# A change to a kernel

A Trainium2 kernel in raw Bass. Each change is traced through the code before it is run; then its result is given, and at the end why.

## The inputs

From the reference program:

~~~python
D_MODEL = 1024
BATCH = 1
SEQ = 512
DEPTH = 2
CHUNK = 64
HEAD_DIM = 64
ATTN_HEADS = 8
ATTN_KV_HEADS = 2
ATTN_GROUP = ATTN_HEADS // ATTN_KV_HEADS
WINDOW = 128
WINDOW_CHUNKS = WINDOW // CHUNK
HGRN_HEADS = 8
HGRN_K = 64
HGRN_V = 64
ATTN_WIDTH = ATTN_HEADS * HEAD_DIM
ATTN_KV_WIDTH = ATTN_KV_HEADS * HEAD_DIM
HGRN_KW = HGRN_HEADS * HGRN_K
HGRN_WIDTH = HGRN_HEADS * HGRN_V
MIX_WIDTH = ATTN_WIDTH + HGRN_WIDTH
IN_COLS = ATTN_WIDTH + 2 * ATTN_KV_WIDTH + 2 * HGRN_KW + 2 * HGRN_WIDTH
D_FF = 2816
REL_BUCKETS = 32
REL_MAX_DIST = 128
NORM_EPS = 1e-6
NEG_INF = -1e30
kernel_name = 'hymba_swa_sink_hgrn2_macaron_sandwich'
_drawn_inputs = setup_inputs
def setup_inputs(seed: int = 0) -> dict:
    key = jax.random.key(seed)
    ks = jax.random.split(key, 12)
    f32 = jnp.float32
    x = jax.random.normal(ks[0], (BATCH, SEQ, D_MODEL), f32)
    norm_gains = 1.0 + 0.05 * jax.random.normal(ks[1], (DEPTH, 6, D_MODEL), f32)
    w_ffn_in = jax.random.normal(ks[2], (DEPTH, 2, D_MODEL, 2 * D_FF), f32) * D_MODEL ** -0.5
    w_ffn_out = jax.random.normal(ks[3], (DEPTH, 2, D_FF, D_MODEL), f32) * D_FF ** -0.5
    w_in = jax.random.normal(ks[4], (DEPTH, D_MODEL, IN_COLS), f32) * D_MODEL ** -0.5
    w_out = jax.random.normal(ks[5], (DEPTH, MIX_WIDTH, D_MODEL), f32) * MIX_WIDTH ** -0.5
    attn_sinks = 0.5 * jax.random.normal(ks[6], (DEPTH, ATTN_HEADS), f32)
    attn_out_gain = 1.0 + 0.05 * jax.random.normal(ks[7], (DEPTH, ATTN_WIDTH), f32)
    rel_bias = 0.5 * jax.random.normal(ks[8], (REL_BUCKETS, ATTN_HEADS), f32)
    hgrn_lb_logits = 0.5 * jax.random.normal(ks[9], (DEPTH, HGRN_KW), f32)
    hgrn_norm_gain = 1.0 + 0.05 * jax.random.normal(ks[10], (DEPTH, HGRN_WIDTH), f32)
    return {'x': x, 'norm_gains': norm_gains, 'w_ffn_in': w_ffn_in, 'w_ffn_out': w_ffn_out,
            'w_in': w_in, 'w_out': w_out, 'attn_sinks': attn_sinks, 'attn_out_gain': attn_out_gain,
            'rel_bias': rel_bias, 'hgrn_lb_logits': hgrn_lb_logits, 'hgrn_norm_gain': hgrn_norm_gain}
def setup_inputs(seed=0):
    import zlib
    import numpy as np
    out = dict(_drawn_inputs(seed))
    spreads = {}
    factors = {'attn_sinks': 8.0}
    for name, (base, spread) in spreads.items():
        noise = np.random.default_rng([zlib.crc32(name.encode()), seed]).standard_normal(out[name].shape)
        drawn = base * np.exp(spread * noise) if base else spread * noise
        out[name] = __import__('jax').numpy.asarray(drawn.astype(out[name].dtype))
    for name, factor in factors.items():
        out[name] = (out[name] * factor).astype(out[name].dtype)
    return out
~~~

## The kernel

This version passes the check below. Parts that the changes do not touch are left out, as marked.

~~~python
from contextlib import ExitStack
import numpy as np
import concourse.bass as bass
from concourse import mybir
from concourse.alu_op_type import AluOpType as ALU
ACT = mybir.ActivationFunctionType
F32 = mybir.dt.float32
F32R = mybir.dt.float32r
U32 = mybir.dt.uint32
AX_X = mybir.AxisListType.X
P = 128
DEPTH, SEQ, D_MODEL, D_FF = 2, 512, 1024, 2816
HEADS, HEAD_DIM, CHUNK = 8, 64, 64
WINDOW = 2 * CHUNK
KT = D_MODEL // P
FT = D_FF // P
NT = HEADS // 2
BUCKETS, REL_MAX_DIST = 32, 128
NORM_EPS = 1e-6
# ... lines 20 to 28 stand in the diff
CW = TILES * P
DOWN_CHUNKS = -(-FT // TILES)
FFN_IN, FFN_OUT = 2 * FT, KT * DOWN_CHUNKS
KV_CHUNKS = 4
C_UP0 = 0
# ... lines 34 to 36 left out
C_GROUPS = C_GROUP0 + 4
C_OUT = C_GROUPS + 4 * NT
C_UP1 = C_OUT + KT
C_DOWN1 = C_UP1 + FFN_IN
LAYER_CHUNKS = C_DOWN1 + FFN_OUT
# ... lines 42 to 44 left out
J_KV = J_DOWN0 + KT
J_GROUP0 = J_KV + 2
J_GROUPS = J_GROUP0 + 4
# ... lines 48 to 50 left out
LAYER_JOBS = J_DOWN1 + KT
# ... lines 52 to 55 left out
P_GAIN, P_YA, P_YH, P_SINK, P_LB = 0, 6 * KT, 6 * KT + NT, 6 * KT + 2 * NT, 6 * KT + 3 * NT
P_COLS = P_LB + NT
def t5_bucket_one_hot():
# ... lines 59 to 63 left out
    return (bucket[None, :] == np.arange(BUCKETS)[:, None]).astype(np.float32)
def level_masks():
    out = np.zeros((P, NLEV, P // 2), np.uint32)
    key = np.arange(P)
    for n, m in enumerate(HALVES):
# ... lines 69 to 74 stand in the diff
            return scope.enter_context(nc.sbuf_tensor(name, shape, dt))
        def sem(name):
            return ctx.enter_context(nc.semaphore(name))
        X = sb("X", [P, KT, SEQ])
        HHI = sb("HHI", [P, KT, SEQ], F32R)
        HLO = sb("HLO", [P, KT, SEQ], F32R)
        RAW = sb("RAW", [P, RAW_SLOTS, CW])
        WHI = sb("WHI", [P, SPLIT_SLOTS, CW], F32R)
        WLO = sb("WLO", [P, SPLIT_SLOTS, CW], F32R)
        Y = sb("Y", [P, KT, SEQ])
# ... lines 85 to 87 left out
        SQ = sb("SQ", [P, SQ_SLOTS, SEQ])
        TMP = sb("TMP", [P, SEQ])
        UB = sb("UB", [P, SEQ])
        ones = sb("ones", [P, P])
        block_ones = sb("block_ones", [P, P])
        ident = sb("ident", [P, P])
# ... lines 94 to 100 stand in the diff
        lb = sb("lb", [P, 2 * NT])
        small = sb("small", [P, 3, 8])
        edec = sb("edec", [P, HCHUNKS])
        with ExitStack() as ffn_scope:
            UHI = sb("UHI", [P, FT, SEQ], F32R, ffn_scope)
# ... lines 106 to 109 left out
        KZ = sb("KZ", [P, NLEV, SEQ])
        QC = sb("QC", [P, NLEV, HCHUNKS, P // 2])
        SM = sb("SM", [P, 2, HCHUNKS, P])
        S = sb("S", [P, 8 * WINDOW + 8])
        PT = sb("PT", [P, 8, P])
        PROJ = sb("PROJ", [P, 4, SEQ])
        GATE = sb("GATE", [P, 4, SEQ])
        BC = sb("BC", [P, SEQ])
        KK = sb("KK", [P, SEQ])
        DD = sb("DD", [P, 4, SEQ])
        QB = sb("QB", [P, SEQ])
# ... lines 121 to 127 left out
        SIGF, SIGNF, SIGQ, LF = (GATE[:, n, :] for n in range(4))
        bank = [ctx.enter_context(nc.psum_tensor(f"bank{n}", [P, SEQ], F32)) for n in range(8)]
        rel_scratch = nc.dram_tensor("rel_scratch", (CHUNK * HEADS * RELS,), F32, kind="Internal").ap()
# ... lines 131 to 135 left out
        w_hi = sem("w_hi")
        w_split = sem("w_split")
        w_used = sem("w_used")
        proj_free = sem("proj_free")
        sq_done = sem("sq_done")
        sq_free = sem("sq_free")
        start_credit = sem("start_credit")
        const_dma = sem("const_dma")
# ... lines 144 to 168 left out
        pv_full = sem("pv_full")
        ya_ready = sem("ya_ready")
        sig_ready = sem("sig_ready")
        fg_ready = sem("fg_ready")
        lf_ready = sem("lf_ready")
        bc_ready = sem("bc_ready")
        edec_ready = sem("edec_ready")
        exponent = sem("exponent")
        decay = sem("decay")
        staged = sem("staged")
# ... lines 179 to 183 left out
        st_ready = sem("st_ready")
        lv_full = sem("lv_full")
        lv_used = sem("lv_used")
        o_full = sem("o_full")
        o_ready = sem("o_ready")
# ... lines 189 to 198 left out
        held = sem("held")
        block = ctx.enter_context(nc.Block())
        @block.sync
        def _(sp):
            sp.dma_start(par[:], params).then_inc(const_dma, 16)
            for half in range(2):
                dst = par[half * 64:half * 64 + 64, :, P_SINK:P_SINK + NT]
                src = sinks[:, half * NT:half * NT + NT].unsqueeze(0).to_broadcast([64, DEPTH, NT])
                sp.wait_ge(const_dma, 16 * (1 + half))
# ... lines 208 to 214 stand in the diff
            sp.wait_ge(setup, 3)
            sp.dma_start(rel_scratch.rearrange("(q c) -> q c", q=CHUNK), relT).then_inc(setup_dma, 16)
            sp.wait_ge(setup_dma, 16)
            for half in range(2):
                base = half * NT * RELS + CHUNK - 1
                src = bass.AP(tensor=rel_scratch.tensor, offset=base,
                              ap=[[HEADS * RELS - 1, CHUNK], [RELS, NT], [1, WINDOW]])
                sp.dma_start(bias[half * 64:half * 64 + 64, :, :], src).then_inc(setup_dma, 16)
            with sp.Fori(1, DEPTH * LAYER_CHUNKS // RAW_SLOTS) as i:
                for n in range(RAW_SLOTS):
                    sp.wait_ge(w_split, i * RAW_SLOTS + (n + 1))
                    sp.dma_start(RAW[:, n, :], stream[i * RAW_SLOTS + n]).then_inc(w_dma[n], 16)
            for k in range(KT):
                sp.wait_ge(x_ready, 8 * (3 * DEPTH) + k + 1)
                sp.dma_start(out[:, k, :], X[:, k, :]).then_inc(stored, 16)
            sp.wait_ge(stored, 16 * KT)
        @block.gpsimd
        def _(pool):
# ... lines 233 to 236 left out
            pool.drain()
            for h in range(2):
                pool.memset(block_ones[64 * h:64 * h + 64, 64 * h:64 * h + 64], 1.0)
                pool.drain()
            pool.affine_select(out=ident[:], in_=ident[:], compare_op=ALU.not_equal, fill=1.0, base=0,
                               pattern=[[-1, P]], channel_multiplier=1)
            pool.drain()
            pool.memset(small[:, 2, 0:1], 0.0).then_inc(w_split, RAW_SLOTS)
            pool.memset(small[:, 2, 1:2], 0.0).then_inc(w_used, SPLIT_SLOTS)
# ... lines 246 to 256 stand in the diff
                n = c % RAW_SLOTS
                assert per % RAW_SLOTS == 0
                act.wait_ge(w_dma[n], (L * (LAYER_CHUNKS // RAW_SLOTS) + i * (per // RAW_SLOTS) + (c // RAW_SLOTS + 1)) * 16)
                act.wait_ge(w_used, L * LAYER_CHUNKS + i * per + (c + 1))
                act.activation(WHI[:, n % 2, :], RAW[:, n, :], ACT.Copy).then_inc(w_hi, 1)
            def square(L, q, src):
                act.wait_ge(sq_free, L * LAYER_SQ + (q + 1))
                act.activation(SQ[:, q % 2, :], src, ACT.Square).then_inc(sq_done, 1)
            def rsqrt_mean(dst, src, count):
                act.activation(dst, src, ACT.Ln, scale=1.0 / count, bias=eps[:, 0:1])
                act.drain()
                return act.activation(dst, dst, ACT.Exp, scale=-0.5)
            def pre(L, s):
# ... lines 270 to 272 left out
                for k in range(KT):
                    act.wait_ge(x_ready, (L * 3 + s) * 8 + (k + 1))
                    act.activation(HHI[:, k, :], X[:, k, :], ACT.Copy, scale=gain[:, k:k + 1]).then_inc(h_hi, 1)
# ... lines 276 to 297 left out
            def ffn(L, s):
# ... lines 299 to 303 left out
                with act.Fori(0, FT // 2) as i:
                    for b in range(2):
# ... lines 306 to 309 left out
                        act.activation(TMP[:], TMP[:], ACT.Silu).then_inc(silu_ready, 1)
# ... lines 311 to 315 left out
            def mixer(L):
# ... lines 317 to 321 left out
                for half in range(2):
                    act.wait_ge(vwin_full, L * 2 + (half + 1))
                    act.activation(vwin[:, 4 * half:4 * half + 4, :].rearrange("p a b -> p (a b)"), bank[6 + half][:],
                                   ACT.Copy).then_inc(vwin_ready, 1)
                with act.Fori(0, NT) as t:
                    it = L * NT + t
# ... lines 328 to 384 stand in the diff
                for t in range(NT):
                    act.wait_ge(o_ready, (L + 1) * NT)
                    act.activation(DD[:, t, :], Y[:, NT + t, :], ACT.Square).then_inc(yh_sq, 1)
                for t in range(NT):
                    act.wait_ge(yh_sum, L * NT + (t + 1))
                    rsqrt_mean(DD[:, t, :], bank[YH_BANK[t]][:], HEAD_DIM).then_inc(yh_r, 1)
                act.preload_act_table_set("sigmoid_and_others")
                act.wait_ge(proj_free, L * LAYER_JOBS + (J_OUT + PROJ_BANKS))
                act.activation(GATE[:], G[:], ACT.Sigmoid).then_inc(g_sig, 1)
                for k in range(KT):
                    act.wait_ge(z_ready, L * KT + (k + 1))
                    act.activation(HHI[:, k, :], Y[:, k, :], ACT.Copy).then_inc(z_hi, 1)
# ... lines 397 to 400 left out
            act.activation(lbw[:, 2:4, :], lbw[:, 0:2, :], ACT.Exp).then_inc(setup_act, 1)
            with act.Fori(0, DEPTH) as L:
                split_hi(L, 0)
                split_hi(L, 1)
                ffn(L, 0)
                mixer(L)
# ... lines 407 to 416 stand in the diff
                    w = slice(at * P, at * P + P)
# ... lines 418 to 424 stand in the diff
            def total(src, b, squares, done, lhs=None):
                pe.wait_ge(*squares)
                pe.matmul(bank[b][:], (lhs or ones)[:], src, start=True, stop=True).then_inc(done, 1)
            def pre_total(L, s):
                total(SS[:], 4, (sq_free, L * LAYER_SQ + (Q_PRE[s] + KT + SQ_SLOTS)), pre_sum)
            def down(L, s, c0, j0, width, hi, lo, h=None):
                per = -(-width // TILES)
                for i in range(2):
                    for b in range(4):
                        bank_free(L, j0 + 4 * i + b)
                        for n in range(per):
                            tiles = [(k - n * TILES, k, k == 0, k == width - 1)
                                     for k in range(n * TILES, min(width, (n + 1) * TILES))]
                            first = h is not None and i == 0 and b == 0
                            chunk(L, c0 + (4 * i + b) * per + n, tiles, hi, lo, b,
                                  h_sem=h[0] if first else None, h_value=h[1] if first else None)
                total(SS[:], 4, (sq_free, L * LAYER_SQ + (Q_POST[s] + KT + SQ_SLOTS)), post_sum)
            def ffn(L, s):
                c0, j0, c1, j1 = ((C_UP0, J_UP0, C_DOWN0, J_DOWN0), None, (C_UP1, J_UP1, C_DOWN1, J_DOWN1))[s]
                h_value = (L * 3 + s) * 8
# ... lines 445 to 458 left out
            def mixer(L):
                for n in range(KV_CHUNKS):
# ... lines 461 to 463 left out
                    chunk(L, C_KV + n, ks, HHI, HLO, n // 2, h_sem=h_lo if n < 2 else None, h_value=(L * 3 + 1) * 8)
                    if n == 1:
                        pre_total(L, 1)
                for n in range(4):
                    bank_free(L, J_GROUP0 + n, back=2 if n < 2 else 4)
                    chunk(L, C_GROUP0 + n, FULL, HHI, HLO, n)
                pe.wait_ge(proj_free, L * LAYER_JOBS + (J_KV + 2 + PROJ_BANKS))
                for n in range(8):
                    ins = pe.transpose(bank[6 + n // 4][:, (n % 4) * P:(n % 4) * P + P], vT[:, CHUNK * n:CHUNK * n + P], ident[:])
                    if n % 4 == 3:
# ... lines 474 to 499 stand in the diff
                            rows = slice(64 * h, 64 * h + 64)
# ... lines 501 to 515 stand in the diff
                        for h in range(2):
                            rows = slice(64 * h, 64 * h + 64)
# ... lines 518 to 549 stand in the diff
                            dst = bank[6][rows, c * P:c * P + P]
                            ins = pe.matmul(dst, VTOK[:, c, rows], SM[:, h, c, :], start=True, stop=(c == 0))
                            if c > 0:
# ... lines 553 to 558 stand in the diff
                        pe.wait_ge(ya_r, L + 1)
                    total(DD[:, t, :], YH_BANK[t], (yh_sq, L * NT + (t + 1)), yh_sum, block_ones)
                down(L, 1, C_OUT, J_OUT, KT, HHI, HLO, (z_lo, L * 8))
            pe.wait_ge(const_ready, 1)
            pe.wait_ge(setup, 2)
# ... lines 564 to 572 left out
        def _(dve):
            def take(L, c, dst, src, i=0, per=0, jobs_r=True):
                dve.wait_ge(w_used, L * LAYER_CHUNKS + i * per + (c + 1 + SPLIT_SLOTS))
# ... lines 576 to 606 left out
            def ffn(L, s):
                c0, j0, c1, j1 = ((C_UP0, J_UP0, C_DOWN0, J_DOWN0), None, (C_UP1, J_UP1, C_DOWN1, J_DOWN1))[s]
                pre(L, s)
                with dve.Fori(0, FT // 2) as i:
                    for b in range(2):
# ... lines 612 to 617 left out
                        dve.tensor_tensor(UB[:], UB[:], TMP[:], ALU.mult).then_inc(u_ready, 1)
# ... lines 619 to 623 left out
            def mixer(L):
# ... lines 625 to 629 left out
                take(L, C_KV + 1, kT[:, CHUNK:], bank[0][:]).then_inc(proj_free, 1)
                take(L, C_KV + 3, vT[:, CHUNK:], bank[1][:]).then_inc(proj_free, 1)
                dve.memset(RP[:], 0.0)
                chunked = lambda a: a.rearrange("p (c j) -> p c j", c=HCHUNKS)
                with dve.Fori(0, NT) as t:
# ... lines 635 to 643 stand in the diff
                    for a, z, k0 in ((0, 1, CHUNK), (1, 4, 0), (4, 8, 0)):
                        src = bank[4 + a // 4][:].rearrange("p (n k) -> p n k", n=4)[:, a % 4:a % 4 + z - a, k0:]
                        dve.scalar_tensor_tensor(out=Slog[:, a:z, k0:], in0=src, scalar=HEAD_DIM ** -0.5,
                                                 in1=bias_t[:, :, k0:].to_broadcast([P, z - a, WINDOW - k0]),
                                                 op0=ALU.mult, op1=ALU.add)
                    dve.drain()
                    top = small[:, 0, :]
                    dve.tensor_reduce(top, Slog, AX_X, ALU.max)
                    dve.drain()
                    dve.tensor_scalar(top, top, sink, None, ALU.max)
                    dve.drain()
# ... lines 655 to 666 stand in the diff
                    dve.drain()
                    dve.tensor_tensor(total, total, Ssink, ALU.add)
                    dve.drain()
                    dve.reciprocal(inverse, total)
# ... lines 671 to 719 stand in the diff
                    dve.wait_ge(ds_full, it + 1)
                    dve.wait_ge(edec_ready, it + 1)
                    dve.tensor_copy(ST[:, 0, :], bank[7][:, 0:64])
                    for c in range(1, HCHUNKS - 1):
                        dve.drain()
# ... lines 725 to 753 stand in the diff
                    dve.wait_ge(z_hi, L * KT + (k + 1))
                    dve.tensor_tensor(HLO[:, k, :], Y[:, k, :], HHI[:, k, :], ALU.subtract).then_inc(z_lo, 1)
                dve.wait_ge(ya_r, L + 1)
                for k in range(NT):
                    dve.scalar_tensor_tensor(out=Y[:, k, :], in0=Y[:, k, :], scalar=cur[:, P_YA + k:P_YA + k + 1],
                                             in1=RP[:], op0=ALU.mult, op1=ALU.mult).then_inc(z_ready, 1)
# ... lines 760 to 764 left out
                for k in range(NT):
# ... lines 766 to 768 left out
                    dve.drain()
                    dve.tensor_tensor(Y[:, NT + k, :], Y[:, NT + k, :], G[:, k, :], ALU.mult).then_inc(z_ready, 1)
# ... lines 771 to 784 left out
            dve.drain()
            dve.reciprocal(lbw[:, 5, :], lbw[:, 4, :])
            dve.drain()
            dve.tensor_tensor(lbw[:, 0, :], lbw[:, 2, :], lbw[:, 5, :], ALU.mult)
            dve.tensor_tensor(lbw[:, 1, :], lbw[:, 3, :], lbw[:, 5, :], ALU.mult)
            dve.drain()
            dve.tensor_tensor(lb_all[:, 0, 0:NT], lbw[:, 0, :], lbw[:, 0, :], ALU.subtract)
            dve.tensor_tensor(lbw[:, 1, :], lbw[:, 0, :], lbw[:, 1, :], ALU.add)
            dve.drain()
            dve.tensor_tensor(lb_all[:, 1, 0:NT], lbw[:, 1, :], lbw[:, 0, :], ALU.subtract)
            dve.drain()
            dve.tensor_scalar(lb_all[:, :, NT:], lb_all[:, :, 0:NT], -1.0, 1.0, ALU.mult, ALU.add)
            dve.wait_ge(setup_pe, 1)
            for n in range(4):
                ins = dve.tensor_copy(relT[:, 2 * n * RELS:2 * (n + 1) * RELS], bank[n][0:CHUNK, 0:2 * RELS])
            ins.then_inc(setup, 1)
# ... lines 801 to 807 stand in the diff
                dve.drain()
                for s in (0, 2):
                    g = cur[:, P_GAIN + (2 * s + 1) * KT:P_GAIN + (2 * s + 2) * KT]
                    ins = dve.tensor_scalar(g, g, 0.5, None, ALU.mult)
                ins.then_inc(cur_ready, 1)
# ... lines 813 to 817 left out
def weight_stream(w_ffn_in, w_ffn_out, w_in, w_out):
    def columns(w):
        k, n = w.shape[0] // P, w.shape[1] // P
        return w.reshape(k, P, n, P).transpose(2, 1, 0, 3)
    def chunks(tiles, sizes):
        n = tiles.shape[0]
        out = np.zeros((n, len(sizes), P, TILES, P), tiles.dtype)
        at = 0
# ... lines 826 to 829 left out
    def paired(w, axis):
        order = [t + NT * half for t in range(NT) for half in range(2)]
        shape = w.shape
        w = w.reshape(shape[:axis] + (HEADS, HEAD_DIM) + shape[axis + 1:])
        return np.take(w, order, axis=axis).reshape(shape)
    width, kv = HEADS * HEAD_DIM, 2 * HEAD_DIM
    parts = []
    for layer in range(DEPTH):
# ... lines 838 to 844 left out
        w = w_in[layer]
        at = 0
        cut = []
        for size in (width, kv, kv, width, width, width, width):
            cut.append(w[:, at:at + size])
# ... lines 850 to 856 stand in the diff
        parts.append(chunks(columns(rows), [TILES]))
        ffn(1)
    out = np.concatenate(parts, axis=0)
    assert out.shape == (DEPTH * LAYER_CHUNKS, P, CW)
    return out
def kernel(x, norm_gains, w_ffn_in, w_ffn_out, w_in, w_out, attn_sinks, attn_out_gain,
# ... lines 863 to 873 left out
    params[:, :, P_LB:P_COLS] = by_partition(hgrn_lb_logits)
    arrays = {
        "xT": np.ascontiguousarray(np.asarray(x)[0].reshape(SEQ, KT, P).transpose(2, 1, 0)),
        "stream": weight_stream(*(np.asarray(w) for w in (w_ffn_in, w_ffn_out, w_in, w_out))),
        "params": params,
# ... lines 879 to 885 stand in the diff
    out = nc.dram_tensor("yT", (P, KT, SEQ), F32, kind="ExternalOutput").ap()
    build_program(nc, *args, out)
    result = run_bass_kernel_spmd(nc, [arrays], core_ids=[0])
    yT = result.results[0]["yT"]
    return yT.transpose(2, 1, 0).reshape(1, SEQ, D_MODEL)
~~~

## The check

Each version is built for the chip and then run in the instruction-level simulator with its race detector on. The run must end, and the outputs must be finite and agree with the reference within bounds. A version can fail by a data race, a semaphore race, a deadlock, NaN or inf, wrong values, a read of memory that it has not written, or a refusal by the build. The simulator fills memory that was never written with NaN and refuses most reads of bytes that still belong to an earlier tile.

## Change 1, to the kernel above

~~~diff
--- before.py
+++ after.py
@@ -20,9 +20,12 @@
 NEG_INF = -1e30
 FG_MIN = 2.0 ** -63
 HCHUNKS = SEQ // P
-HALVES = [64, 32, 16, 8, 4, 2, 1]
+HALVES = [64, 32, 16, 8, 4, 2]
 NLEV = len(HALVES)
-STAGES = NLEV + 2
+STAGES = NLEV + 3
+DD_SLOTS = 4
+F, QA, Q, I = range(4)
+SCORE_SETS = NLEV // 2 + 1
 RELS = WINDOW + CHUNK - 1
 RAW_SLOTS, SPLIT_SLOTS, PROJ_BANKS, SQ_SLOTS = 4, 2, 4, 2
 TILES = 8
@@ -69,6 +72,9 @@
         for q in range(P // 2):
             out[:, n, q] = (key // (2 * m) == q // m) & (key % (2 * m) < m)
     return out.reshape(P, -1)
+def pair_mask():
+    key, query = np.arange(P)[:, None], np.arange(P)[None, :]
+    return ((key // 2 == query // 2) & (key <= query)).astype(np.uint32)
 def build_program(nc, xT, stream, params, sinks, rel_bias, one_hot, masks, out):
     with ExitStack() as ctx:
         def sb(name, shape, dt=F32, scope=ctx):
@@ -94,7 +100,8 @@
         par = sb("par", [P, DEPTH, P_COLS])
         cur = sb("cur", [P, P_COLS])
         bias = sb("bias", [P, NT, WINDOW])
-        level_mask = sb("level_mask", [P, NLEV * (P // 2)], U32)
+        mask_sb = sb("mask_sb", [P, NLEV * (P // 2) + P], U32)
+        pair_sb = mask_sb[:, NLEV * (P // 2):]
         eps = sb("eps", [P, 1])
         lbw = sb("lbw", [P, 6, NT])
         lb_all = sb("lb_all", [P, DEPTH, 2 * NT])
@@ -208,7 +215,7 @@
                 sp.dma_start(dst, src).then_inc(const_dma, 16)
             sp.dma_start(rel_sb, rel_bias).then_inc(const_dma, 16)
             sp.dma_start(oh_sb, one_hot).then_inc(const_dma, 16)
-            sp.dma_start(level_mask[:], masks).then_inc(const_dma, 16)
+            sp.dma_start(mask_sb[:], masks).then_inc(const_dma, 16)
             sp.dma_start(X[:], xT).then_inc(const_dma, 16)
             for n in range(RAW_SLOTS):
                 sp.dma_start(RAW[:, n, :], stream[n]).then_inc(w_dma[n], 16)
@@ -246,11 +253,46 @@
             pool.memset(small[:, 2, 2:3], 0.0).then_inc(proj_free, PROJ_BANKS)
             pool.memset(small[:, 2, 3:4], 0.0).then_inc(sq_free, SQ_SLOTS)
             pool.memset(small[:, 2, 4:5], 0.0).then_inc(const_ready, 1)
-            with pool.Fori(0, DEPTH * LAYER_CHUNKS // RAW_SLOTS) as i:
-                for n in range(RAW_SLOTS):
-                    pool.wait_ge(w_hi, i * RAW_SLOTS + (n + 1))
-                    pool.tensor_tensor(WLO[:, n % 2, :], RAW[:, n, :], WHI[:, n % 2, :], ALU.subtract)\
-                        .then_inc(w_split, 1)
+            def split_lo(L, c, i=0, per=0):
+                n = c % RAW_SLOTS
+                pool.wait_ge(w_hi, L * LAYER_CHUNKS + i * per + (c + 1))
+                pool.tensor_tensor(WLO[:, n % 2, :], RAW[:, n, :], WHI[:, n % 2, :], ALU.subtract).then_inc(w_split, 1)
+            def exponents(n, it):
+                if n > DD_SLOTS:
+                    pool.wait_ge(staged, it * STAGES + (n - DD_SLOTS + 1))
+                dst = DD[:, n % DD_SLOTS, :]
+                if n == 1:
+                    chunked = lambda a: a.rearrange("p (c j) -> p c j", c=HCHUNKS)
+                    ins = pool.tensor_tensor(chunked(dst), chunked(BC[:]),
+                                             chunked(BC[:])[:, :, P - 1:P].to_broadcast([P, HCHUNKS, P]), ALU.subtract)
+                else:
+                    m = HALVES[n - 2] if n < STAGES - 1 else 1
+                    blocks = BC[:].rearrange("p (b j) -> p b j", j=2 * m)
+                    ins = pool.tensor_tensor(dst.rearrange("p (b j) -> p b j", j=2 * m), blocks,
+                                             blocks[:, :, m - 1:m].to_broadcast([P, SEQ // (2 * m), 2 * m]), ALU.subtract)
+                ins.then_inc(exponent, 1)
+            with pool.Fori(0, DEPTH) as L:
+                with pool.Fori(0, (C_GROUPS + 2) // RAW_SLOTS) as i:
+                    for n in range(RAW_SLOTS):
+                        split_lo(L, n, i, RAW_SLOTS)
+                for c in range((C_GROUPS + 2) // RAW_SLOTS * RAW_SLOTS, C_GROUPS + 2):
+                    split_lo(L, c)
+                with pool.Fori(0, NT) as t:
+                    it = L * NT + t
+                    split_lo(L, C_GROUPS + 2, t, 4)
+                    pool.wait_ge(bc_ready, it + 1)
+                    for n in range(1, 6):
+                        exponents(n, it)
+                    split_lo(L, C_GROUPS + 3, t, 4)
+                    for n in range(6, STAGES):
+                        exponents(n, it)
+                    split_lo(L, C_GROUPS + 4, t, 4)
+                    split_lo(L, C_GROUPS + 5, t, 4)
+                for c in range(C_OUT + 2, C_OUT + 4):
+                    split_lo(L, c)
+                with pool.Fori(0, (LAYER_CHUNKS - C_OUT - 4) // RAW_SLOTS) as i:
+                    for n in range(RAW_SLOTS):
+                        split_lo(L, C_OUT + 4 + n, i, RAW_SLOTS)
         @block.scalar
         def _(act):
             def split_hi(L, c, i=0, per=0):
@@ -328,57 +370,60 @@
                     def ahead(n):
                         split_hi(L, C_GROUPS + n + 2, t, 4)
                     def decays(n):
-                        act.wait_ge(exponent, it * STAGES + (n + 1))
-                        act.wait_ge(staged, it * STAGES + (n + 1))
-                        src, dst = DD[:, n % 2, :], DD[:, 2 + n % 2, :]
+                        dst = DD[:, n % DD_SLOTS, :]
+                        if n > 0:
+                            act.wait_ge(exponent, it * (STAGES - 1) + n)
                         if n == 0:
-                            ins = act.activation(dst, src, ACT.Exp, scale=-1.0)
+                            ins = act.activation(dst, BC[:], ACT.Exp)
                         elif n == 1:
-                            ins = act.activation(dst, src, ACT.Exp)
+                            ins = act.activation(dst, dst, ACT.Exp, scale=-1.0)
+                        elif n == STAGES - 1:
+                            act.wait_ge(staged, it * STAGES + (STAGES - 2))
+                            act.activation(DD[:, 1, :], dst, ACT.Exp, scale=-1.0)
+                            ins = act.activation(DD[:, 2, :], dst, ACT.Exp)
                         else:
                             m = HALVES[n - 2]
-                            src = src.rearrange("p (b u m) -> p b u m", u=2, m=m)
                             dst = dst.rearrange("p (b u m) -> p b u m", u=2, m=m)
-                            act.activation(dst[:, :, 0, :], src[:, :, 0, :], ACT.Exp, scale=-1.0)
-                            ins = act.activation(dst[:, :, 1, :], src[:, :, 1, :], ACT.Exp)
+                            act.activation(dst[:, :, 0, :], dst[:, :, 0, :], ACT.Exp, scale=-1.0)
+                            ins = act.activation(dst[:, :, 1, :], dst[:, :, 1, :], ACT.Exp)
                         ins.then_inc(decay, 1)
                     act.preload_act_table_set("sigmoid_and_others")
-                    act.wait_ge(proj_free, L * LAYER_JOBS + t * 4 + (J_GROUP0 + 2 + PROJ_BANKS))
-                    act.activation(SIGF, PROJ[:, 0, :], ACT.Sigmoid)
-                    act.activation(SIGNF, PROJ[:, 0, :], ACT.Sigmoid, scale=-1.0)
-                    act.activation(SIGQ, PROJ[:, 1, :], ACT.Sigmoid).then_inc(sig_ready, 1)
+                    act.wait_ge(proj_free, L * LAYER_JOBS + t * 4 + (J_GROUP0 + 3 + PROJ_BANKS))
+                    act.activation(SIGF, PROJ[:, F, :], ACT.Sigmoid)
+                    act.activation(SIGNF, PROJ[:, F, :], ACT.Sigmoid, scale=-1.0)
+                    act.activation(SIGQ, PROJ[:, Q, :], ACT.Sigmoid).then_inc(sig_ready, 1)
                     act.preload_act_table_set("natural_log_exp_and_others")
+                    act.wait_ge(fg_ready, it + 1)
+                    act.activation(LF, SIGF, ACT.Ln).then_inc(lf_ready, 1)
+                    ahead(0)
                     act.wait_ge(logit_ready, it + 1)
                     act.activation(S[:], S[:], ACT.Exp).then_inc(exp_ready, 1)
-                    act.wait_ge(fg_ready, it + 1)
-                    act.activation(LF, SIGF, ACT.Ln).then_inc(lf_ready, 1)
                     act.wait_ge(bc_ready, it + 1)
                     act.activation(edec[:], BC[:].rearrange("p (c j) -> p c j", c=HCHUNKS)[:, :, P - 1], ACT.Exp)\
                         .then_inc(edec_ready, 1)
-                    decays(0)
-                    decays(1)
-                    ahead(0)
+                    for n in range(3):
+                        decays(n)
                     for half in range(2):
                         act.wait_ge(pt_full, it * 2 + (half + 1))
                         act.activation(PT[:, 4 * half:4 * half + 4, :].rearrange("p a b -> p (a b)"),
                                        bank[6 + half][:], ACT.Copy).then_inc(pt_ready, 1)
-                    decays(2)
+                    ahead(1)
                     decays(3)
-                    ahead(1)
-                    decays(4)
-                    decays(5)
-                    act.wait_ge(ya_ready, it + 1)
+                    act.wait_ge(pv_full, it + 1)
                     act.wait_ge(sq_free, L * LAYER_SQ + t + (Q_YA + 2))
-                    act.activation(SQ[:, 0, :], Y[:, bass.ds(t, 1), :].rearrange("p a n -> p (a n)"), ACT.Square)\
-                        .then_inc(sq_done, 1)
+                    act.activation(SQ[:, 0, :], bank[4][:], ACT.Square).then_inc(sq_done, 1)
+                    act.activation(Y[:, bass.ds(t, 1), :].rearrange("p a n -> p (a n)"), bank[4][:], ACT.Copy)\
+                        .then_inc(ya_ready, 1)
                     act.wait_ge(vtok_full, it + 1)
                     act.activation(VTOK[:].rearrange("p a b -> p (a b)"), bank[5][:], ACT.Copy).then_inc(vtok_ready, 1)
                     act.wait_ge(kht_full, it + 1)
                     act.activation(KHT[:].rearrange("p a b -> p (a b)"), bank[6][:], ACT.Copy).then_inc(kht_ready, 1)
+                    for n in range(4, STAGES):
+                        decays(n)
                     ahead(2)
-                    decays(6)
-                    decays(7)
-                    decays(8)
+                    act.wait_ge(o_full, it + 1)
+                    act.activation(Y[:, bass.ds(t + NT, 1), :].rearrange("p a n -> p (a n)"), bank[6][:], ACT.Copy)\
+                        .then_inc(o_ready, 1)
                     ahead(3)
                 act.wait_ge(ya_sum, L + 1)
                 rsqrt_mean(RP[:], bank[4][:], ACT_WIDTH).then_inc(ya_r, 1)
@@ -407,10 +452,12 @@
                 ffn(L, 2)
         @block.tensor
         def _(pe):
-            def chunk(L, c, tiles, hi, lo, b, i=0, per=0, h_sem=None, h_value=None):
+            def chunk(L, c, tiles, hi, lo, b, i=0, per=0, h_sem=None, h_value=None,
+                      ready=True, done=True):
                 slot = c % 2
                 assert per % 2 == 0
-                pe.wait_ge(w_split, L * LAYER_CHUNKS + i * per + (c + 1 + RAW_SLOTS))
+                if ready:
+                    pe.wait_ge(w_split, L * LAYER_CHUNKS + i * per + (c + 1 + RAW_SLOTS))
                 for at, k, first, last in tiles:
                     if h_sem is not None:
                         pe.wait_ge(h_sem, h_value + (k + 1))
@@ -418,7 +465,8 @@
                     pe.matmul(bank[b][:], WHI[:, slot, w], hi[:, k, :], start=first, stop=False)
                     pe.matmul(bank[b][:], WHI[:, slot, w], lo[:, k, :], start=False, stop=False)
                     ins = pe.matmul(bank[b][:], WLO[:, slot, w], hi[:, k, :], start=False, stop=last)
-                ins.then_inc(w_used, 1)
+                if done:
+                    ins.then_inc(w_used, 1)
             def bank_free(L, j, i=0, per=0, back=PROJ_BANKS):
                 pe.wait_ge(proj_free, L * LAYER_JOBS + i * per + (j + 1 + PROJ_BANKS - back))
             FULL = [(k, k, k == 0, k == KT - 1) for k in range(KT)]
@@ -474,26 +522,53 @@
                         ins.then_inc(vwin_full, 1)
                 with pe.Fori(0, NT) as t:
                     it = L * NT + t
-                    def next_group(n):
-                        bank_free(L, J_GROUPS + n, t, 4)
-                        chunk(L, C_GROUPS + n, FULL, HHI, HLO, n, t, 4)
-                    pe.wait_ge(proj_free, L * LAYER_JOBS + t * 4 + (J_GROUP0 + 4 + PROJ_BANKS))
+                    def next_group(n, k0=0, k1=KT):
+                        if k0 == 0:
+                            bank_free(L, J_GROUPS + n, t, 4)
+                        chunk(L, C_GROUPS + n, FULL[k0:k1], HHI, HLO, n, t, 4, ready=k0 == 0, done=k1 == KT)
+                    def scores(n):
+                        b = 4 + 2 * (n % 2)
+                        if n == 0:
+                            pe.wait_ge(ya_ready, it + 1)
+                        elif n == 1:
+                            pe.wait_ge(st_ready, it + 1)
+                        else:
+                            pe.wait_ge(lv_used, it * SCORE_SETS + (n - 1))
+                        pe.wait_ge(staged, it * STAGES + min(2 * n + 4, STAGES))
+                        for l in range(2 * n, min(2 * n + 2, NLEV)):
+                            for c in range(HCHUNKS):
+                                for h in range(2):
+                                    rows = slice(64 * h, 64 * h + 64)
+                                    at = (l - 2 * n) * 256 + c * 64
+                                    ins = pe.matmul(bank[b + h][:, at:at + 64], KZ[rows, l, c * P:c * P + P],
+                                                    QC[rows, l, c, :], start=True, stop=True)
+                        if 2 * n >= NLEV:
+                            for c in range(HCHUNKS):
+                                for h in range(2):
+                                    rows = slice(64 * h, 64 * h + 64)
+                                    ins = pe.matmul(bank[b + h][:, c * P:c * P + P], KK[rows, c * P:c * P + P],
+                                                    PROJ[rows, Q, c * P:c * P + P], start=True, stop=True)
+                        ins.then_inc(lv_full, 1)
+                    next_group(0, 0, 4)
+                    pe.wait_ge(proj_free, L * LAYER_JOBS + t * 4 + (J_GROUP0 + 2 + PROJ_BANKS))
                     pe.sem_inc(held)
                     for n in range(8):
                         for h in range(2):
                             rows = slice(64 * h, 64 * h + 64)
                             ins = pe.matmul(bank[4 + n // 4][rows, (n % 4) * P:(n % 4) * P + P],
-                                            PROJ[rows, 3, CHUNK * n:CHUNK * n + CHUNK],
+                                            PROJ[rows, QA, CHUNK * n:CHUNK * n + CHUNK],
                                             kT[rows, CHUNK * n:CHUNK * n + P], start=True, stop=True)
                     ins.then_inc(qk_full, 1)
-                    next_group(0)
+                    next_group(0, 4, 8)
+                    next_group(1)
                     pe.wait_ge(p_ready, it + 1)
+                    pe.wait_ge(o_ready, it)
                     pe.wait_ge(vwin_ready, L * 2 + 2)
                     for n in range(8):
                         ins = pe.transpose(bank[6 + n // 4][:, (n % 4) * P:(n % 4) * P + P], Slog[:, n, :], ident[:])
                         if n % 4 == 3:
                             ins.then_inc(pt_full, 1)
-                    next_group(1)
+                    next_group(2, 0, 2)
                     pe.wait_ge(pt_ready, it * 2 + 2)
                     for n in range(8):
                         for h in range(2):
@@ -501,15 +576,14 @@
                             ins = pe.matmul(bank[4][rows, CHUNK * n:CHUNK * n + CHUNK], vwin[:, n, rows],
                                             PT[:, n, rows], start=True, stop=True)
                     ins.then_inc(pv_full, 1)
-                    next_group(2)
                     for c in range(HCHUNKS):
-                        ins = pe.transpose(bank[5][:, c * P:c * P + P], PROJ[:, 2, c * P:c * P + P], ident[:])
+                        ins = pe.transpose(bank[5][:, c * P:c * P + P], PROJ[:, I, c * P:c * P + P], ident[:])
                     ins.then_inc(vtok_full, 1)
-                    pe.wait_ge(staged, it * STAGES + 3)
+                    pe.wait_ge(staged, it * STAGES + 2)
                     for c in range(HCHUNKS):
                         ins = pe.transpose(bank[6][:, c * P:c * P + P], KH[:, c * P:c * P + P], ident[:])
                     ins.then_inc(kht_full, 1)
-                    next_group(3)
+                    next_group(2, 2, 4)
                     pe.wait_ge(vtok_ready, it + 1)
                     pe.wait_ge(kht_ready, it + 1)
                     for c in range(HCHUNKS - 1):
@@ -518,32 +592,15 @@
                             ins = pe.matmul(bank[7][rows, 64 * c:64 * c + 64], KHT[:, c, rows], VTOK[:, c, rows],
                                             start=True, stop=True)
                     ins.then_inc(ds_full, 1)
-                    for n in range(4):
-                        b = 4 + 2 * (n % 2)
-                        levels = range(2 * n, min(2 * n + 2, NLEV))
-                        if n == 0:
-                            pe.wait_ge(ya_ready, it + 1)
-                        elif n == 1:
-                            pe.wait_ge(st_ready, it + 1)
-                        else:
-                            pe.wait_ge(lv_used, it * 5 + (n - 1))
-                        pe.wait_ge(staged, it * STAGES + (levels[-1] + 5))
-                        for l in levels:
-                            for c in range(HCHUNKS):
-                                for h in range(2):
-                                    rows = slice(64 * h, 64 * h + 64)
-                                    at = (l - 2 * n) * 256 + c * 64
-                                    ins = pe.matmul(bank[b + h][:, at:at + 64], KZ[rows, l, c * P:c * P + P],
-                                                    QC[rows, l, c, :], start=True, stop=True)
-                        ins.then_inc(lv_full, 1)
-                    pe.wait_ge(lv_used, it * 5 + 3)
-                    for c in range(HCHUNKS):
-                        for h in range(2):
-                            rows = slice(64 * h, 64 * h + 64)
-                            ins = pe.matmul(bank[4 + h][:, c * P:c * P + P], KK[rows, c * P:c * P + P],
-                                            PROJ[rows, 1, c * P:c * P + P], start=True, stop=True)
-                    ins.then_inc(lv_full, 1)
-                    pe.wait_ge(lv_used, it * 5 + 5)
+                    scores(0)
+                    next_group(2, 4, 6)
+                    scores(1)
+                    next_group(2, 6, 8)
+                    scores(2)
+                    next_group(3, 0, 3)
+                    scores(3)
+                    next_group(3, 3, 6)
+                    pe.wait_ge(lv_used, (it + 1) * SCORE_SETS)
                     for h in range(2):
                         rows = slice(64 * h, 64 * h + 64)
                         for c in range(HCHUNKS):
@@ -553,6 +610,7 @@
                                 ins = pe.matmul(dst, ST[rows, c - 1, :], QB[rows, c * P:c * P + P],
                                                 start=False, stop=True)
                     ins.then_inc(o_full, 1)
+                    next_group(3, 6, 8)
                 total(RP[:], 4, (sq_free, L * LAYER_SQ + (Q_YA + NT + SQ_SLOTS)), ya_sum)
                 for t in range(NT):
                     if YH_BANK[t] == 4:
@@ -635,9 +693,14 @@
                     it = L * NT + t
                     sink = cur[:, bass.ds(t + P_SINK, 1)]
                     lower, upper = lb[:, bass.ds(t, 1)], lb[:, bass.ds(t + NT, 1)]
-                    F, Q, I, QA = (PROJ[:, n, :] for n in range(4))
                     for n in range(4):
                         take(L, C_GROUP0 + n, PROJ[:, n, :], bank[n][:], t, 4).then_inc(proj_free, 1)
+                    dve.wait_ge(sig_ready, it + 1)
+                    dve.tensor_scalar(SIGF, SIGF, upper, lower, ALU.mult, ALU.add)
+                    dve.drain()
+                    dve.tensor_scalar(SIGF, SIGF, FG_MIN, None, ALU.max).then_inc(fg_ready, 1)
+                    dve.tensor_scalar(KK[:], SIGNF, upper, None, ALU.mult)
+                    dve.tensor_tensor(PROJ[:, Q, :], PROJ[:, Q, :], SIGQ, ALU.mult)
                     dve.wait_ge(qk_full, it + 1)
                     bias_t = bias[:, bass.ds(t, 1), :]
                     dve.memset(Slog[:, 0, 0:CHUNK], NEG_INF)
@@ -655,12 +718,11 @@
                     dve.tensor_scalar(Ssink, top, sink, -1.0, ALU.subtract, ALU.mult)
                     dve.tensor_tensor(Slog, Slog, top.unsqueeze(2).to_broadcast([P, 8, WINDOW]), ALU.subtract)\
                         .then_inc(logit_ready, 1)
-                    dve.wait_ge(sig_ready, it + 1)
-                    dve.tensor_scalar(SIGF, SIGF, upper, lower, ALU.mult, ALU.add)
-                    dve.drain()
-                    dve.tensor_scalar(SIGF, SIGF, FG_MIN, None, ALU.max).then_inc(fg_ready, 1)
-                    dve.tensor_scalar(KK[:], SIGNF, upper, None, ALU.mult)
-                    dve.tensor_tensor(Q, Q, SIGQ, ALU.mult)
+                    dve.wait_ge(lf_ready, it + 1)
+                    for c in range(HCHUNKS):
+                        w = slice(c * P, c * P + P)
+                        ins = dve.tensor_tensor_scan(BC[:, w], ones[:], LF[:, w], 0.0, ALU.mult, ALU.add)
+                    ins.then_inc(bc_ready, 1)
                     dve.wait_ge(exp_ready, it + 1)
                     total, inverse = small[:, 1, :], small[:, 2, :]
                     dve.tensor_reduce(total, Slog, AX_X, ALU.add)
@@ -671,49 +733,46 @@
                     dve.drain()
                     dve.tensor_tensor(Slog, Slog, inverse.unsqueeze(2).to_broadcast([P, 8, WINDOW]), ALU.mult)\
                         .then_inc(p_ready, 1)
-                    dve.wait_ge(lf_ready, it + 1)
-                    for c in range(HCHUNKS):
-                        w = slice(c * P, c * P + P)
-                        ins = dve.tensor_tensor_scan(BC[:, w], ones[:], LF[:, w], 0.0, ALU.mult, ALU.add)
-                    ins.then_inc(bc_ready, 1)
-                    dve.drain()
-                    def exponents(n):
-                        dst = DD[:, n % 2, :]
-                        if n == 0:
-                            ins = dve.tensor_tensor(chunked(dst), chunked(BC[:]),
-                                                    chunked(BC[:])[:, :, P - 1:P].to_broadcast([P, HCHUNKS, P]), ALU.subtract)
-                        elif n == 1:
-                            ins = dve.tensor_copy(dst, BC[:])
-                        else:
-                            m = HALVES[n - 2]
-                            blocks = BC[:].rearrange("p (b j) -> p b j", j=2 * m)
-                            ins = dve.tensor_tensor(dst.rearrange("p (b j) -> p b j", j=2 * m), blocks,
-                                                    blocks[:, :, m - 1:m].to_broadcast([P, SEQ // (2 * m), 2 * m]), ALU.subtract)
-                        ins.then_inc(exponent, 1)
                     def stage(n):
                         dve.wait_ge(decay, it * STAGES + (n + 1))
-                        e = DD[:, 2 + n % 2, :]
+                        e, q = DD[:, n % DD_SLOTS, :], PROJ[:, Q, :]
                         if n == 0:
+                            ins = dve.tensor_tensor(QB[:], q, e, ALU.mult)
+                        elif n == 1:
                             ins = dve.tensor_tensor(KH[:], KK[:], e, ALU.mult)
-                        elif n == 1:
-                            ins = dve.tensor_tensor(QB[:], Q, e, ALU.mult)
+                        elif n == STAGES - 1:
+                            dve.sem_inc(held)
+                            dve.drain()
+                            dve.tensor_tensor(q, q, DD[:, 2, :], ALU.mult)
+                            ins = dve.tensor_tensor(KK[:], KK[:], DD[:, 1, :], ALU.mult)
                         else:
                             l, m = n - 2, HALVES[n - 2]
                             halves = lambda a: a.rearrange("p (b u m) -> p b u m", u=2, m=m)
                             packed = QC[:, l, :, :].rearrange("p c j -> p (c j)").rearrange("p (b m) -> p b m", m=m)
-                            dve.tensor_tensor(packed, halves(Q)[:, :, 1, :], halves(e)[:, :, 1, :], ALU.mult)
+                            dve.tensor_tensor(packed, halves(q)[:, :, 1, :], halves(e)[:, :, 1, :], ALU.mult)
                             ins = dve.tensor_tensor(halves(KZ[:, l, :])[:, :, 0, :], halves(KK[:])[:, :, 0, :],
                                                     halves(e)[:, :, 0, :], ALU.mult)
                         ins.then_inc(staged, 1)
-                        if n + 2 < STAGES:
-                            exponents(n + 2)
-                    exponents(0)
-                    exponents(1)
-                    for n in range(6):
-                        stage(n)
-                    dve.wait_ge(pv_full, it + 1)
-                    dve.tensor_copy(Y[:, bass.ds(t, 1), :].rearrange("p a n -> p (a n)"), bank[4][:]).then_inc(ya_ready, 1)
-                    for n in range(6, STAGES):
+                    def pick(n):
+                        b = 4 + 2 * (n % 2)
+                        dve.wait_ge(lv_full, it * SCORE_SETS + (n + 1))
+                        dve.sem_inc(held)
+                        for l in range(2 * n, min(2 * n + 2, NLEV)):
+                            m = HALVES[l]
+                            dve.drain()
+                            mask = mask_sb[:, 64 * l:64 * l + 64].rearrange("p (b m) -> p b m", m=m)
+                            for h in range(2):
+                                at = (l - 2 * n) * 256
+                                src = bank[b + h][:, at:at + 256].rearrange("p (c b m) -> p c b m", c=HCHUNKS, m=m)
+                                dst = SM[:, h, :, :].rearrange("p c (b u m) -> p c b u m", u=2, m=m)[:, :, :, 1, :]
+                                ins = dve.copy_predicated(dst, mask.unsqueeze(1).to_broadcast([P, HCHUNKS, 64 // m, m]), src)
+                        if 2 * n >= NLEV:
+                            dve.drain()
+                            for h in range(2):
+                                ins = dve.copy_predicated(SM[:, h, :, :], pair_sb.unsqueeze(1).to_broadcast([P, HCHUNKS, P]),
+                                                          bank[b + h][:].rearrange("p (c j) -> p c j", c=HCHUNKS))
+                        ins.then_inc(lv_used, 1)
+                    for n in range(5):
                         stage(n)
                     dve.wait_ge(sq_done, L * LAYER_SQ + t + (Q_YA + 1))
                     dve.tensor_tensor(RP[:], RP[:], SQ[:, 0, :], ALU.add).then_inc(sq_free, 1)
@@ -725,29 +784,14 @@
                         ins = dve.scalar_tensor_tensor(out=ST[:, c, :], in0=ST[:, c - 1, :], scalar=edec[:, c:c + 1],
                                                        in1=bank[7][:, 64 * c:64 * c + 64], op0=ALU.mult, op1=ALU.add)
                     ins.then_inc(st_ready, 1)
-                    for n in range(4):
-                        b = 4 + 2 * (n % 2)
-                        dve.wait_ge(lv_full, it * 5 + (n + 1))
-                        dve.sem_inc(held)
-                        for l in range(2 * n, min(2 * n + 2, NLEV)):
-                            m = HALVES[l]
-                            dve.drain()
-                            mask = level_mask[:, 64 * l:64 * l + 64].rearrange("p (b m) -> p b m", m=m)
-                            for h in range(2):
-                                at = (l - 2 * n) * 256
-                                src = bank[b + h][:, at:at + 256].rearrange("p (c b m) -> p c b m", c=HCHUNKS, m=m)
-                                dst = SM[:, h, :, :].rearrange("p c (b u m) -> p c b u m", u=2, m=m)[:, :, :, 1, :]
-                                ins = dve.copy_predicated(dst, mask.unsqueeze(1).to_broadcast([P, HCHUNKS, 64 // m, m]), src)
-                        ins.then_inc(lv_used, 1)
-                    dve.drain()
-                    dve.wait_ge(lv_full, it * 5 + 5)
-                    dve.sem_inc(held)
-                    for h in range(2):
-                        ins = dve.copy_predicated(SM[:, h, :, :], ident[:].bitcast(U32).unsqueeze(1).to_broadcast([P, HCHUNKS, P]),
-                                                  bank[4 + h][:].rearrange("p (c j) -> p c j", c=HCHUNKS))
-                    ins.then_inc(lv_used, 1)
-                    dve.wait_ge(o_full, it + 1)
-                    dve.tensor_copy(Y[:, bass.ds(t + NT, 1), :].rearrange("p a n -> p (a n)"), bank[6][:]).then_inc(o_ready, 1)
+                    stage(5)
+                    pick(0)
+                    stage(6)
+                    stage(7)
+                    pick(1)
+                    stage(8)
+                    pick(2)
+                    pick(3)
                 for n in range(NT):
                     take(L, C_GROUPS + 4 * (NT - 1) + n, G[:, n, :], bank[n][:]).then_inc(proj_free, 1)
                 def z_low(k):
@@ -801,7 +845,6 @@
             dve.wait_ge(setup_dma, 48)
             dve.wait_ge(const_ready, 1)
             dve.memset(TMP[:, 0:1], 0.0).then_inc(x_ready, KT)
-            dve.memset(TMP[:, 1:2], 0.0).then_inc(staged, 2)
             with dve.Fori(0, DEPTH) as L:
                 dve.tensor_copy(cur[:], par[:, bass.ds(L, 1), :].rearrange("p a n -> p (a n)"))
                 dve.tensor_copy(lb[:], lb_all[:, bass.ds(L, 1), :].rearrange("p a n -> p (a n)"))
@@ -850,7 +893,7 @@
             at += size
         qa, ka, va, qh, fh, ih, gh = cut
         parts.append(chunks(columns(np.concatenate([ka, va], axis=1)), [4, 4]))
-        group = [columns(a) for a in (fh, qh, ih, paired(qa, 1))]
+        group = [columns(a) for a in (fh, paired(qa, 1), qh, ih)]
         parts.append(chunks(np.stack(group, axis=1).reshape((-1,) + group[0].shape[1:]), [TILES]))
         parts.append(chunks(columns(gh), [TILES]))
         rows = np.concatenate([paired(w_out[layer, :width], 0), w_out[layer, width:]], axis=0)
@@ -879,7 +922,7 @@
         "sinks": np.ascontiguousarray(attn_sinks),
         "rel_bias": np.ascontiguousarray(rel_bias),
         "one_hot": t5_bucket_one_hot(),
-        "masks": level_masks(),
+        "masks": np.concatenate([level_masks(), pair_mask()], axis=1),
     }
     nc = bacc.Bacc("TRN2", target_bir_lowering=False, num_devices=1)
     args = [nc.dram_tensor(n, a.shape, mybir.dt.from_np(a.dtype), kind="ExternalInput").ap() for n, a in arrays.items()]
~~~

### Trace

1. The hunks in order.
- Constants: `HALVES` loses 1, so `NLEV`=6, `STAGES`=9, `DD_SLOTS`=4, `SCORE_SETS`=4; the names `F, QA, Q, I` index `PROJ`.
- `pair_mask`, `mask_sb` [128, 512] and its tail `pair_sb`, with the DMA into it.
- GpSimd: `split_lo` and `exponents` take over the weight split and the writes to `DD`.
- ScalarE: `decays` in place on `DD`, new order of `ahead`, and the copies of banks 4 and 6 into `Y`.
- TensorE: `chunk` gains `ready`/`done`; `scores` uses banks 4 to 7; `next_group` is cut into pieces.
- VectorE: the gate work moves up, `stage` and `pick` are interleaved, and the priming of `staged` by 2 goes.
- Host: group columns become f, qa, q, i; `masks` is concatenated.

2. Shapes of the masks. `level_masks()` gives 6·64=384 columns and `pair_mask()` 128, in all 512, equal to `mask_sb`. Both are uint32. For pairs, key//2==query//2 and key<=query covers the removed m=1 level and the diagonal. The host order f, qa, q, i agrees with F=0, QA=1, Q=2, I=3. This place is consistent.

3. Does the weight split cover every chunk in order? C_KV=44+24=68, C_GROUP0=72, C_GROUPS=76, C_OUT=92, LAYER_CHUNKS=168. The first loop runs 78//4=19 trips, chunks 0 to 75, then 76 and 77. Trip t does 78+4t to 81+4t, ending at 93. Then 94, 95, then 72/4=18 trips for 96 to 167. All 168 appear once, and every `n` is c%4 because the chunks of successive trips and layers differ by multiples of 4. Counts are right.

4. Can the split deadlock in the head loop, L=0, t=0? `split_lo` of 78 needs `ahead(0)`, which needs w_used 79, that is chunk 76 finished: `next_group(0, 4, 8)` after `qk_full`. ScalarE reaches `ahead(0)` after `fg_ready`, which VectorE gives before waiting on `qk_full`. Chunk 79 needs `ahead(1)`, after `pt_full`, which follows `next_group(1)`; its chunk 77 is already split. `ahead(2)` needs chunk 78 finished, at `next_group(2, 6, 8)` after `scores(1)`. That needs staged 6 and `st_ready`, both before `pick(1)`. `ahead(3)` needs chunk 79, done after `o_full`, and the copy that gives `o_ready` stands before it. No cycle appears.

5. Do stage, decay and exponent counts close? `exponent` gets 8 per trip and `decays(n)` waits `it * 8 + n`. `staged` and `decay` get 9 per trip. `decays(8)` waits staged 7, so stages 5 and 6, users of slots 1 and 2, are done before it writes `DD[:, 1]` and `DD[:, 2]`. VectorE gives staged 7 after `pick(0)`, whose `scores(0)` wants staged 4. `scores(1)` wants 6, `scores(2)` 8, `scores(3)` min(10, 9)=9; stage 8 comes before `pick(2)`. Progress holds to the last set, and lv_used reaches 4.

6. Who may write each `DD` slot? Slot use is n%4: n=0 in slot 0, 1 in 1, 2 in 2, 3 in 3, 4 in 0, 5 in 1, 6 in 2, 7 in 3, 8 in 0. For n=0 there is no exponent; ScalarE writes slot 0 directly with `ins = act.activation(dst, BC[:], ACT.Exp)`, and VectorE reads it at stage 0 in `dve.tensor_tensor(QB[:], q, e, ALU.mult)`.
GpSimd guards its writes with `if n > DD_SLOTS: pool.wait_ge(staged, it * STAGES + (n - DD_SLOTS + 1))`. For n=5 that is staged 2, so stage 1 is done; for n=8, staged 5, so stage 4 is done. Those are right.

7. What guards n=4? 4 > 4 is false, so no wait is issued. The target is `DD[:, 4 % 4, :]`, slot 0, the slot that `decays(0)` fills and stage 0 reads. GpSimd's path is: w_hi for chunk 78, `pool.wait_ge(bc_ready, it + 1)`, then exponents 1, 2, 3 and 4 without any wait. ScalarE's path after the same `bc_ready` is `edec`, then `decays(0)`, with no wait on `exponent` for n=0.

8. Does another line order them? The w_hi for chunk 78 is raised by `ahead(0)`, which precedes `decays(0)`, so it says nothing about it. `bc_ready` precedes both. `decays(4)` waits exponent 4, but `decays(0)` is earlier on ScalarE and does not. The next staged wait on GpSimd is at n=5, after the write. The overview page of the Trainium skill says that engines run in parallel and synchronize only through semaphores. So at trip 0 the GpSimd write of slot 0 is unordered with the ScalarE write and with VectorE's stage 0 read, which additionally waits behind the softmax work on VectorE. That read comes after `exp_ready` and several long VectorE operations, so an overlap in time or an overwritten `Exp(BC)` is likely as well. The fault recurs in all 8 trips.

9. Slots across trips. `exponents(1)` of the next trip writes slot 1, read by stage 8. The next `bc_ready` comes from VectorE after stage 8, so slots 1, 2 and 3 are safe. `BC` is rewritten only after stage 8, whose decay waited for exponent 8. These close.

10. PSUM. `scores(0)` takes banks 4, 5 after `ya_ready` and the earlier `vtok_ready`; `scores(1)` takes 6, 7 after `st_ready` and `kht_ready`; later sets wait `lv_used` of two sets before. The new P transposes into bank 6 wait `o_ready` ≥ it, covering ScalarE's copy. The next QK into banks 4, 5 comes after all four picks. No bank conflict is seen.

11. In-place `KK` and `Q` at stage 8: VectorE's earlier readers are in front of a drain, and PE's `scores(3)` waits staged 9. The next trip's takes and the write of `KK` come after `pick(3)`, which saw lv_full 4. Closed.

12. Weighing. Semaphore counts, progress, masks and banks hold. The unguarded n=4 write is an unordered access on every schedule, detectable in the first mixer trip, whereas wrong values in `QB` or level 2 would be seen only at the final comparison. Forecast: a data race on `DD[:, 0, :]`.

Verdict before the run: it fails with a data race (chance of passing: 3 in 100).

### Result

The version failed with a data race.

~~~text
RaceCondition: Single-core race (core 0)
WRITE(DD) without proper synchronization with prior op WRITE(DD) which is Activation instruction #179, but this WRITE is only synchronized with Activation instructions through #176.
Prior Instruction I-860 : ACT Activation out=[dt.float32@DD_set:[[2048, 128], [1, 512]]] in=[dt.float32@BC_set:[[512, 128], [1, 512]], 0, 1, 0] func=ActivationFunctionType.Exp  update:S[decay]++1
Current Instruction I-215 :  PL TensorTensor out=[dt.float32@DD_set:[[2048, 128], [1, 512]]] in=[dt.float32@BC_set:[[512, 128], [1, 512]], dt.float32@BC_set+15:[[512, 128], [32, 16], [0, 32]]] op=AluOpType.subtract  update:S[exponent]++1
~~~

## Trying a fix

Step 7 found this. I-215, reading `BC_set+15` in blocks of 32, is GpSimd's `exponents(4)`; I-860 is ScalarE's `decays(0)`, activation #179, while GpSimd is synchronized only through #176. The guard `n > DD_SLOTS` must include n=4, so that it waits for stage 0.

~~~diff
--- before.py
+++ after.py
@@ -259,5 +259,5 @@
                 pool.tensor_tensor(WLO[:, n % 2, :], RAW[:, n, :], WHI[:, n % 2, :], ALU.subtract).then_inc(w_split, 1)
             def exponents(n, it):
-                if n > DD_SLOTS:
+                if n >= DD_SLOTS:
                     pool.wait_ge(staged, it * STAGES + (n - DD_SLOTS + 1))
                 dst = DD[:, n % DD_SLOTS, :]
~~~

For n=4 GpSimd now waits for staged `it * STAGES + 1`. Stage 0 waited for the decay of `decays(0)`, so both the write and the read of slot 0 come first. The new wait cannot close a cycle: stages 0 and 1 need only exponent 1 and chunks already split, and n=5 already waited for staged 2. Other slots and counts close on a recount; the main risk is a second fault behind the first. Chance of passing: 88 in 100.

The patched version passed the check.

The run confirms that the one guard was the only fault the check met, with the change otherwise intact; the patched version was not run on a chip. The patch cures the fault: the program now issues a wait that it lacked. It gives up only the overlap of level 2's subtract with `decays(0)` and stage 0, which shared storage forbids. For n=5 to 8 the waits in `exponents` already covered the last reader of the slot.

## Why change 1 failed

The rule is the overview page's: engines run in parallel and synchronize only through semaphores. Before the change ScalarE wrote its factors to slots of their own, 2 and 3, after waiting on `exponent` and `staged`, and VectorE refilled slots 0 and 1 in its own order, behind the `decay` wait of `stage(n)`.

A chip could be harmed too (not run): if the subtract lands between the `Exp` and stage 0's read, `QB` takes the wrong factor; if it lands before the `Exp`, the `Exp` overwrites level 2's exponents.

The trace in hindsight. The forecast was right. Steps 7 and 8 decided it and hold. Step 3's start values, "C_KV=44+24=68, C_GROUP0=72", rest on left-out constant lines, though they fit the printed `FFN_IN`, `FFN_OUT` and `KV_CHUNKS`. Stage 0's read in step 8 is a second pair that the message does not name, and the same wait covers it. The pass of the patched version supports the closures in steps 4, 5, 9, 10 and 11 for the simulator only.

To carry over. When items counted from 0 share a ring of N slots, whichever engine fills each of them, test the guard at index N, the first reuse, and check that a wait or another ordering puts the last use of that slot, write or read, before the new write.
